# A change to a kernel

A Trainium2 kernel in Tile for eight cores. Each change is traced through the code before it is run; then its result is given, and at the end why.

## The inputs

From the reference program:

~~~python
D_MODEL = 1024
BATCH = 1
SEQ = 512
DEPTH = 1
PLE_DIM = 256
CONV_CH = 512
CONV_WIDTH = 31
ATTN_HEADS = 4
ATTN_HD = 64
ATTN_VD = 2 * ATTN_HD
ATTN_QK = ATTN_HEADS * 2 * ATTN_HD
ATTN_W = ATTN_HEADS * ATTN_VD
POOL_CH = 512
POOL_WINDOWS = (2, 4, 8, 16)
POOL_GROUPS = 4
POOL_GC = POOL_CH // POOL_GROUPS
N_BRANCH = 3
D_FF = 4 * D_MODEL
REL_BUCKETS = 32
REL_MAX_DIST = 128
Q_BLOCK = 128
EPS = 1e-6
IN_SPLITS = (CONV_CH, CONV_CH, ATTN_QK, ATTN_QK, ATTN_W, POOL_CH, N_BRANCH * D_MODEL)
D_IN = CONV_CH * 2 + ATTN_QK * 2 + ATTN_W + POOL_CH + N_BRANCH * D_MODEL
kernel_name = "hybrid_gated_conv_diffattn_pool_block"
_drawn_inputs = setup_float32
def setup_float32(seed: int = 0) -> dict:
    key = jax.random.key(0)
    ks = jax.random.split(key, 32)
    f32 = jnp.float32
    def nrm(k, shape, fan_in):
        return jax.random.normal(k, shape, f32) * (fan_in ** -0.5)
    def gain(k, shape):
        return 1.0 + 0.05 * jax.random.normal(k, shape, f32)
    def small(k, shape):
        return 0.02 * jax.random.normal(k, shape, f32)
    L = DEPTH
    return {
        "x": jax.random.normal(ks[0], (BATCH, SEQ, D_MODEL), f32),
        "p": jax.random.normal(ks[1], (DEPTH, BATCH, SEQ, PLE_DIM), f32),
        "rel_bias": 0.5 * jax.random.normal(ks[2], (REL_BUCKETS, ATTN_HEADS), f32),
        "g_pre_mix": gain(ks[3], (L, D_MODEL)),
        "w_in": nrm(ks[4], (L, D_MODEL, D_IN), D_MODEL),
        "conv_dw_w": nrm(ks[5], (L, CONV_WIDTH, 1, CONV_CH), CONV_WIDTH),
        "conv_dw_b": small(ks[6], (L, CONV_CH)),
        "conv_ln_g": gain(ks[7], (L, CONV_CH)),
        "conv_ln_b": small(ks[8], (L, CONV_CH)),
        "w_conv_out": nrm(ks[9], (L, CONV_CH, D_MODEL), CONV_CH),
        "lam_p": 0.1 * jax.random.normal(ks[10], (L, 4, ATTN_HD), f32),
        "subln_g": gain(ks[11], (L, ATTN_VD)),
        "w_attn_out": nrm(ks[12], (L, ATTN_W, D_MODEL), ATTN_W),
        "pool_w": nrm(ks[13], (L, POOL_GROUPS, POOL_GC, POOL_GC), POOL_GC),
        "pool_scale": gain(ks[14], (L, POOL_CH)),
        "w_pool_out": nrm(ks[15], (L, POOL_CH, D_MODEL), POOL_CH),
        "w_out": nrm(ks[16], (L, D_MODEL, D_MODEL), D_MODEL),
        "g_post_mix": gain(ks[17], (L, D_MODEL)),
        "g_pre_mlp": gain(ks[18], (L, D_MODEL)),
        "w_mlp_in": nrm(ks[19], (L, D_MODEL, D_FF), D_MODEL),
        "w_mlp_out": nrm(ks[20], (L, D_FF, D_MODEL), D_FF),
        "g_post_mlp": gain(ks[21], (L, D_MODEL)),
        "w_ple_proj": nrm(ks[22], (L, PLE_DIM, D_MODEL), PLE_DIM),
        "w_ple_gate": nrm(ks[23], (L, D_MODEL, D_MODEL), D_MODEL),
    }
def setup_float32(seed=0):
    import zlib
    import numpy as np
    out = dict(_drawn_inputs(seed))
    spreads = {}
    factors = {'conv_dw_b': 3.995, 'conv_ln_g': 2.897, 'conv_ln_b': 8.0}
    for name, (base, spread) in spreads.items():
        noise = np.random.default_rng([zlib.crc32(name.encode()), seed]).standard_normal(out[name].shape)
        drawn = base * np.exp(spread * noise) if base else spread * noise
        out[name] = __import__('jax').numpy.asarray(drawn.astype(out[name].dtype))
    for name, factor in factors.items():
        out[name] = (out[name] * factor).astype(out[name].dtype)
    return out
def setup_inputs():
    return {k: jnp.asarray(v).astype(jnp.bfloat16) for k, v in setup_float32(0).items()}
~~~

## The kernel

This version passes the check below.

~~~python
import ml_dtypes
import numpy as np
import concourse.tile as tile
from concourse import bass, mybir
from concourse.libnrt import PhysicalAddress, get_dma_mask_from_physical
from concourse.replica_groups import logical_to_physical_core_id
BF = mybir.dt.bfloat16
F = mybir.dt.float32
A = mybir.AluOpType
AF = mybir.ActivationFunctionType
AX = mybir.AxisListType
S = 512
D = 1024
EPS = 1e-6
ALL = ("core_a", "core_b", "hbm")
OFF_CA, OFF_CB, OFF_Q, OFF_K, OFF_V, OFF_PU, OFF_GL = 0, 512, 1024, 1536, 2048, 2560, 3072
def input_shard_spec():
    return {
        "x": (None, ALL, None),
        "p": (None, None, ALL, None),
        "rel_bias": (None, ("core_a", "core_b")),
        "pool_scale": (None, ("core_a", "core_b")),
        "conv_dw_w": (None, None, None, ALL),
        "conv_dw_b": (None, ALL),
        "w_mlp_in": (None, None, ALL),
        "w_mlp_out": (None, ALL, None),
    }
def _bucket(n):
    if n < 16:
        return n
    v = np.float32(np.log(np.float32(n) / np.float32(16))) / np.float32(np.log(128 / 16)) * np.float32(16)
    return min(16 + int(v), 31)
def _constants():
    bf = ml_dtypes.bfloat16
    a = np.zeros((128, 704), np.float32)
    a[:, 0:128] = np.eye(128)
    for p in range(128):
        a[p, 128 + p // 2 * 2] = 1.0
        a[p, 129 + p // 2 * 2] = 1.0
        a[p, 256 + p % 64] = 0.5
    for i in range(384):
        d = 255 - i
        if d >= 0:
            a[_bucket(d), 320 + i] += 1.0
            a[31, 320 + i] -= 1.0
        else:
            a[32, 320 + i] = -1e30
    c = np.zeros((128, 384), np.float32)
    c[:, 0:128] = np.eye(128)[::-1]
    for p in range(128):
        c[p, 128 + p % 64] = 1.0
        c[p, 256 + 64 + p % 64] = 1.0
    bands = np.zeros((8, 128, 272), np.float32)
    for core in range(8):
        w = 2 ** (core // 2 + 1)
        for t in range(128):
            for tp in range(max(0, t - w + 1), t + 1):
                bands[core, tp, t] = 1.0 / w
                bands[core, tp, 144 + t] = 1.0 / min(t + 1, w)
            bands[core, t, t] -= 1.0
            bands[core, t, 144 + t] -= 1.0
        for t in range(16):
            for tp in range(128):
                if tp >= 128 + t - w + 1:
                    bands[core, tp, 128 + t] = 1.0 / w
    return a.astype(bf), c.astype(bf), bands.astype(bf)
def kernel(tc, ins, outs):
    nc = tc.nc
    V, SC, PE, GP, SY = nc.vector, nc.scalar, nc.tensor, nc.gpsimd, nc.sync
    out = outs[0]
    groups = [list(range(8))]
    a_np, c_np, bands_np = _constants()
    a_dr = nc.inline_tensor(a_np, name="csta")
    c_dr = nc.inline_tensor(c_np, name="cstb")
    bands_dr = nc.inline_tensor(bands_np, name="bands")
    hank = nc.dram_tensor("hankel", [1, 384], BF, kind="Internal")
    sync_dep = mybir.DependencyInfo(mybir.DependencyClass.Sync, mybir.DependencyReason.DATA)
    with tc.sbuf_pool(name="sb", bufs=1) as sb, tc.psum_pool(name="ps", bufs=8) as ps:
        def bank(nm, dt=F):
            return ps.tile([128, 512 if dt == F else 1024], dt, name=nm, tag="bk")
        def T(nm, shape, dt=BF, **kw):
            return sb.tile(shape, dt, name=nm, **kw)
        def tmp(nm):
            return sb.tile([128, 512], F, name=nm, tag="tmp", bufs=3)
        h_src = [T(f"hs{i}", [128, 128]) for i in range(4)]
        h_all = [T(f"ha{i}", [128, 8, 128]) for i in range(4)]
        g_src, g_all = [T(f"gs{i}", [128, 8, 64]) for i in range(3)], T("g_all", [128, 8, 192])
        u_src, u_all = T("u_src", [128, 8, 64]), T("u_all", [128, 8, 64])
        p_src, p_all = T("p_src", [128, 8, 64]), T("p_all", [128, 8, 64])
        o_src, o_all = T("o_src", [128, 8, 64]), T("o_all", [128, 8, 64])
        x1_src = [T(f"x1s{i}", [128, 128]) for i in range(4)]
        x1_all = [T(f"x1a{i}", [128, 8, 128]) for i in range(4)]
        f_src = [T(f"fs{i}", [128, 8, 128 if i < 3 else 64]) for i in range(5)]
        f_all = [T(f"fa{i}", [128, 8, 128 if i < 3 else 64]) for i in range(5)]
        y_src = [T(f"ys{i}", [128, 256]) for i in range(2)]
        y_all = [T(f"ya{i}", [128, 8, 256]) for i in range(2)]
        recv = [*h_all, g_all, u_all, p_all, o_all, *x1_all, *f_all, *y_all]
        with tc.collective(replica_groups=groups, shared_outs=[r[:] for r in recv], sems=len(recv) + 3) as cc, tc.manual_schedule():
            sems = list(cc.sems)
            def a2a(dst, src):
                sem = sems.pop()
                inc = cc.remote_dma_broadcast_einops(dst[:], src, remote_sem=sem, rearrange="R p S f -> S p R f")
                cc.wait_inc(sem, inc, acquire=[dst[:]])
            def gather(dst, src):
                sem = sems.pop()
                inc = cc.remote_dma_broadcast_einops(dst[:], src, remote_sem=sem, repeat="R p f -> S p R f")
                cc.wait_inc(sem, inc, acquire=[dst[:]])
            def memset(nm, shape, v, dt=BF):
                t = T(nm, shape, dt)
                V.memset(t[:], v)
                return t
            b3 = lambda ap, k: ap.rearrange("p (k t) -> p k t", k=k)
            bc = lambda ap, k: ap.unsqueeze(1).to_broadcast([128, k, 64])
            bt = lambda ap, k: ap.unsqueeze(2).to_broadcast([128, k, 64])
            xo, gpre, csa, oh = T("xo", [128, 512]), T("gpre", [128, 512]), T("csa", [128, 320]), T("oh", [33, 384])
            SY.dma_start(out=xo[:], in_=ins["x"][0].rearrange("t (h c) -> (t h) c", h=2))
            SC.dma_start(out=csa[:], in_=a_dr[:, 0:320])
            SY.dma_start(out=gpre[:], in_=bass.AP(ins["g_pre_mix"], 0, [[0, 64], [512, 2], [1, 512]]))
            pid = SY.partition_id()
            ident, e2, e2h = csa[:, 0:128], csa[:, 128:256], csa[:, 256:320]
            eh = memset("eh", [128, 2], -0.5, F)
            first = T("first", [128, 1], F)
            SC.activation(first[:], eh[:, 0:1], AF.Exp)
            SC.dma_start(out=oh[:], in_=a_dr[0:33, 320:704])
            up = memset("up", [128, 544], 0.0)
            rel = memset("rel", [33, 1], 1.0)
            taps = memset("taps", [16, 128], 0.0)
            rows = memset("rows", [64, 128], 0.0)
            GP.dma_start(out=rel[0:32, :], in_=ins["rel_bias"][:, :])
            GP.dma_start(out=taps[0:16, 0:64], in_=ins["conv_dw_w"][0, 0:31:2, 0, :])
            GP.dma_start(out=taps[0:15, 64:128], in_=ins["conv_dw_w"][0, 1:31:2, 0, :])
            w_in = ins["w_in"][0].rearrange("(k p) f -> p k f", p=128)
            w_in6 = w_in[:, :, 0:3072].rearrange("p k (c f) -> p k c f", c=6)
            wqk, wc = T("wqk", [128, 8, 2, 64]), T("wc", [128, 8, 2, 64])
            wvp, wgl = T("wvp", [128, 8, 192]), T("wgl", [128, 8, 384])
            cst, bands, hsb = T("cst", [128, 384]), T("bands_sb", [128, 272]), T("hsb", [128, 256])
            anti, e_even, e_odd = cst[:, 0:128], cst[:, 128:256], cst[:, 256:384]
            for i in range(2):
                SY.dma_start(out=wqk[:, :, i, :], in_=w_in6[:, :, 2 + i, bass.ds(pid * 64, 64)])
            for i in range(2):
                SY.dma_start(out=wc[:, :, i, :], in_=w_in6[:, :, i, bass.ds(pid * 64, 64)])
            warm = bank("warm")
            def heat(n):
                for _ in range(n):
                    PE.matmul(warm[:], lhsT=up[:, 0:128], rhs=up[:, 0:512], start=True, stop=True)
            heat(5)
            npow = [0]
            def power(o, i, n, scale=None, after=None):
                npow[0] += 1
                rows_ = o.shape[0]
                v = T(f"pw{npow[0]}", [128, n], F)
                if scale is None:
                    V.tensor_scalar(v[0:rows_, :], i, EPS, None, op0=A.add)
                else:
                    V.tensor_scalar(v[0:rows_, :], i, scale, EPS, op0=A.mult, op1=A.add)
                GP.tensor_tensor(o, v[0:rows_, :], eh[0:rows_, 0:n], op=A.pow)
                if after is not None:
                    V.tensor_scalar(o, o, after, None, op0=A.mult)
            xsq, msh = T("xsq", [128, 512]), T("msh", [128, 1], F)
            SC.activation(xsq[:], xo[:], AF.Square, scale=1.0 / 32, accum_out=msh[:])
            pairf = T("pairf", [128, 128], F)
            V.tensor_copy(pairf[:], e2)
            ms_ps = bank("ms_ps")
            PE.matmul(ms_ps[:, 0:1], lhsT=pairf[:], rhs=msh[:], start=True, stop=True)
            rsx = T("rsx", [128, 1], F)
            power(rsx[:], ms_ps[:, 0:1], 1)
            xg = T("xg", [128, 512])
            V.tensor_tensor(xg[:], xo[:], gpre[:], op=A.mult)
            dgx = T("dgx", [128, 128])
            V.tensor_scalar(dgx[:], ident, rsx[:], None, op0=A.mult)
            heat(1)
            b_ps = bank("b_ps")
            PE.matmul(b_ps[0:1, 0:384], lhsT=rel[:], rhs=oh[:], start=True, stop=True)
            b_row = T("b_row", [1, 384])
            SC.copy(b_row[:], b_ps[0:1, 0:384])
            SC.dma_start(out=hank[:, :], in_=b_row[:])
            ht_ps = bank("ht_ps")
            for c in range(4):
                PE.matmul(ht_ps[:, c * 128:(c + 1) * 128], lhsT=xg[:, c * 128:(c + 1) * 128], rhs=dgx[:], start=True, stop=True)
            for c in range(4):
                src = ht_ps[:, c * 128:(c + 1) * 128].rearrange("p (t h) -> p h t", h=2)
                dst = h_src[c][:].rearrange("p (h t) -> p h t", h=2)
                if c % 2:
                    SC.copy(dst, src)
                else:
                    hs_ins = V.tensor_copy(dst, src)
            for c in range(4):
                gather(h_all[c], h_src[c][:])
            h_of = lambda k: h_all[k % 4][:, :, (k // 4) * 64:(k // 4) * 64 + 64]
            korder = (0, 4, 1, 5, 2, 6, 3, 7)
            ld = SY.dma_start(out=cst[:], in_=c_dr[:, :])
            tc.add_manual_dep(ld.ins, hs_ins.ins.name, sync_dep, reason="exchanges first")
            SY.dma_start(out=hsb[:], in_=bass.AP(hank, 0, [[1, 128], [1, 256]]))
            SY.dma_start(out=wvp[:, :, 128:192], in_=w_in6[:, :, 5, bass.ds(pid * 64, 64)])
            w_last = SY.dma_start(out=wvp[:, :, 0:128], in_=w_in[:, :, bass.ds((pid // 2) * 128 + OFF_V, 128)])
            pw = T("pw", [64, 128])
            SY.dma_start(out=pw[:], in_=ins["pool_w"][0].rearrange("g c d -> (g c) d")[bass.ds(pid * 64, 64), :])
            SY.dma_start(out=bands[:], in_=bands_dr[bass.ds(pid, 1), :, :].rearrange("a p f -> (a p) f"))
            spot, r0 = {}, 0
            for nm in ("conv_dw_b", "conv_ln_g", "conv_ln_b", "pool_scale", "subln_g", "g_post_mix", "g_pre_mlp", "g_post_mlp"):
                if nm == "conv_dw_b":
                    n = 1
                    GP.dma_start(out=rows[0:1, 0:64], in_=ins[nm][0:1, :])
                else:
                    n = ins[nm].shape[1] // 128
                    GP.dma_start(out=rows[r0:r0 + n, :], in_=ins[nm][0].rearrange("(k p) -> k p", p=128))
                spot[nm] = (r0, r0 + n)
                r0 += n
            lamp = T("lamp", [128, 4, 64])
            GP.dma_start(out=lamp[:].rearrange("p a b -> p (a b)"),
                         in_=ins["lam_p"][0].rearrange("a b -> (a b)").unsqueeze(0).partition_broadcast(128).rearrange("p a f -> p (a f)"))
            p_own = T("p_own", [64, 256])
            for t in y_all:
                GP.memset(t[:], 0.0)
            flight = [w_last]
            def held(ins_, n=3):
                if len(flight) >= n:
                    tc.add_manual_dep(ins_.ins, flight[-n].ins.name, sync_dep, reason="keep the DMA queue short")
                flight.append(ins_)
            def load_w(nm, src, kt, n, step):
                w = T(nm, [128, kt, n])
                v = src.rearrange("(k p) f -> p k f", p=128)
                for i in range(0, kt, step):
                    held(SY.dma_start(out=w[:, i:i + step, :], in_=v[:, i:i + step, :]))
                return w
            v_gl = w_in[:, :, bass.ds(pid * 384 + OFF_GL, 384)]
            for i in range(0, 8, 2):
                held(SY.dma_start(out=wgl[:, i:i + 2, :], in_=v_gl[:, i:i + 2, :]), 4)
            wpo = load_w("wpo", ins["w_pool_out"][0], 4, D, 1)
            wco = load_w("wco", ins["w_conv_out"][0], 4, D, 1)
            wao = load_w("wao", ins["w_attn_out"][0], 4, D, 1)
            wo = T("wo", [128, 8, D])
            wo_v = ins["w_out"][0].rearrange("(k p) f -> p k f", p=128)
            wo_pieces = [(kk, i * 256) for kk in (0, 4) for i in range(4)]
            def load_wo(pieces, after=None, n=3):
                for kk, c in pieces:
                    ld = SY.dma_start(out=wo[:, kk:kk + 4, c:c + 256], in_=wo_v[:, kk:kk + 4, c:c + 256])
                    if after is not None:
                        tc.add_manual_dep(ld.ins, after.ins.name, sync_dep, reason="exchanges first")
                    after = None
                    held(ld, n)
            load_wo(wo_pieces[:4])
            w2, wpp, wpg = T("w2", [128, 4, D]), T("wpp", [128, 2, D]), T("wpg", [128, 8, D])
            wpg_v = ins["w_ple_gate"][0].rearrange("(k p) f -> p k f", p=128)
            def load_gate(r, n=3):
                for k in r:
                    held(SY.dma_start(out=wpg[:, k, :], in_=wpg_v[:, k, :]), n)
            def load_rest(after):
                w2_v = ins["w_mlp_out"][0].rearrange("(k p) f -> p k f", p=128)
                for k in (4, 6):
                    ld = SY.dma_start(out=w1[:, k:k + 2, :], in_=w1_v[:, k:k + 2, :])
                    if k == 4:
                        tc.add_manual_dep(ld.ins, after.ins.name, sync_dep, reason="exchanges first")
                    held(ld)
                for k in range(4):
                    held(SY.dma_start(out=w2[:, k, :], in_=w2_v[:, k, :]))
                load_gate(range(2, 8))
            qT, kT = memset("qT", [128, S], 0.0), memset("kT", [128, S], 0.0)
            neg512, ones1 = memset("neg512", [128, 128], -1.0 / 512), memset("ones1", [128, 128], 1.0)
            c512, c128 = memset("c512", [128, 1], 1.0 / 512), memset("c128", [128, 1], 1.0 / 128)
            onesh = memset("onesh", [64, 128], 0.5)
            c4096, c1024 = memset("c4096", [128, 1], 1.0 / 4096), memset("c1024", [128, 1], 1.0 / 1024)
            heat(2)
            tp_ps = bank("tp_ps", BF)
            PE.transpose(tp_ps[:, 0:16], taps[:], ident[0:16, 0:16])
            wt = T("wt", [128, 16], F)
            V.tensor_copy(wt[:], tp_ps[:, 0:16])
            dg = T("dg", [128, 16, 64])
            V.tensor_tensor(dg[:], e2h.unsqueeze(1).to_broadcast([128, 16, 64]),
                            wt[:].unsqueeze(2).to_broadcast([128, 16, 64]), op=A.mult)
            xT_ps = bank("xT_ps", BF)
            for c in range(4):
                PE.transpose(xT_ps[:, c * 128:(c + 1) * 128], xo[:, c * 128:(c + 1) * 128], ident)
            xT = T("xT", [128, 512])
            V.tensor_copy(xT[:].rearrange("p (h c t) -> p c h t", h=2, c=4), xT_ps[:, 0:512].rearrange("p (c t h) -> p c h t", h=2, c=4))
            heat(2)
            def block(t, w, m0, m1, r):
                for i in r:
                    PE.matmul(t[:], lhsT=w[:, korder[i], m0:m1], rhs=h_of(korder[i]), start=i == 0, stop=i == 7)
            wqk_f, wc_f = wqk[:].rearrange("p k c f -> p k (c f)"), wc[:].rearrange("p k c f -> p k (c f)")
            qk, cab = bank("qk"), bank("cab")
            for w, t, r in ((wqk_f, qk, (0, 2)), (wc_f, cab, (0, 2)), (wqk_f, qk, (2, 4)), (wc_f, cab, (2, 4)), (wqk_f, qk, (4, 8))):
                block(t, w, 0, 128, range(*r))
            SC.activation(qT[0:64, :], qk[0:64, :], AF.Copy, scale=0.125)
            V.tensor_copy(kT[0:64, :], qk[64:128, :])
            block(cab, wc_f, 0, 128, range(4, 8))
            nm, pr, sm, rc, dgi, s_ps = {}, {}, {}, {}, {}, {}
            def scores(i):
                n = (i + 1) * 128
                s_ps[i] = s = bank("s_ps")
                PE.matmul(s[:, 0:n], lhsT=qT[:, i * 128:(i + 1) * 128], rhs=kT[:, 0:n], start=True, stop=False)
                if i:
                    PE.matmul(s[:, n - 256:n], lhsT=anti, rhs=hsb[:], start=False, stop=True)
                else:
                    PE.matmul(s[:, 0:128], lhsT=anti, rhs=hsb[:, 128:256], start=False, stop=True)
            def rowmax(i):
                n = (i + 1) * 128
                nm[i] = T(f"nm{i}", [128, 1], F)
                V.tensor_reduce(nm[i][:], s_ps[i][:, 0:n], axis=AX.X, op=A.max, negate=True)
            def expo(i):
                n = (i + 1) * 128
                pr[i], sm[i] = T(f"pr{i}", [128, n]), T(f"sm{i}", [128, 1], F)
                SC.activation(pr[i][:], s_ps[i][:, 0:n], AF.Exp, bias=nm[i][:], accum_out=sm[i][:])
            def recip(i):
                rc[i], dgi[i] = T(f"rc{i}", [128, 1], F), T(f"dg{i}", [128, 128])
                V.reciprocal(rc[i][:], sm[i][:])
                V.tensor_scalar(dgi[i][:], ident, rc[i][:], None, op0=A.mult)
            for i in (3, 2, 1, 0):
                scores(i)
            cth = T("cth", [64, S])
            SC.activation(cth[:], cab[64:128, :], AF.Tanh, scale=0.5)
            rowmax(3)
            expo(3)
            V.scalar_tensor_tensor(up[0:64, 30:542], cth[:], 1.0, cab[0:64, :], op0=A.add, op1=A.mult)
            V.tensor_copy(up[64:128, 29:541], up[0:64, 30:542])
            for i in (2, 1, 0):
                rowmax(i)
                expo(i)
                recip(i + 1)
            vp = T("vp", [128, 4, 192])
            vps = {}
            def vp_mm(t):
                vps[t] = bank("vp_ps")
                for i, k in enumerate(korder):
                    for hh in range(2):
                        PE.matmul(vps[t][hh * 64:hh * 64 + 64, 0:192], lhsT=h_of(k)[:, 2 * t + hh, :], rhs=wvp[:, k, :], start=i == 0, stop=i == 7)
            vp_mm(0)
            rt_ps = bank("rt_ps", BF)
            PE.transpose(rt_ps[:, 0:64], rows[:], ident[0:64, 0:64])
            vp_mm(1)
            recip(0)
            cols = T("cols", [128, 64], F)
            V.tensor_copy(cols[:], rt_ps[:, 0:64])
            V.tensor_copy(vp[:, 0, :], vps[0][:, 0:192])
            V.tensor_copy(vp[:, 1, :], vps[1][:, 0:192])
            col = lambda nm: cols[:, spot[nm][0]:spot[nm][1]]
            cv = bank("cv")
            for j in range(16):
                h2 = (j % 2) * 64
                PE.matmul(cv[h2:h2 + 64, :], lhsT=dg[:, j, :], rhs=up[:, 2 * j:2 * j + 512], start=j < 2, stop=j >= 14)
            SC.activation(u_src[:].rearrange("p s t -> p (s t)"), cv[:], AF.Identity, bias=col("conv_dw_b"))
            a2a(u_all, u_src[:])
            lngh, g08 = T("lngh", [128, 8], F), T("g08", [128, 1], F)
            V.tensor_scalar(lngh[:], cols[:, spot["conv_ln_g"][0]:spot["conv_ln_b"][1]], 0.5, None, op0=A.mult)
            V.tensor_scalar(g08[:], col("subln_g"), 0.8, None, op0=A.mult)
            lprod, lsum = T("lprod", [128, 2, 64], F), T("lsum", [128, 2], F)
            V.tensor_tensor(lprod[:], lamp[:, 0:4:2, :], lamp[:, 1:4:2, :], op=A.mult)
            V.reduce_sum(lsum[:], lprod[:], axis=AX.X)
            lexp, nlam = T("lexp", [128, 2], F), T("nlam", [128, 1], F)
            SC.activation(lexp[:], lsum[:], AF.Exp)
            V.tensor_scalar(nlam[:], lexp[:, 1:2], lexp[:, 0:1], -0.2, op0=A.subtract, op1=A.add)
            pts, pt = {}, {}
            def p_mm(i):
                pts[i] = bank("pt_ps")
                for j in range(i + 1):
                    PE.matmul(pts[i][:, j * 128:(j + 1) * 128], lhsT=pr[i][:, j * 128:(j + 1) * 128], rhs=dgi[i][:], start=True, stop=True)
            def p_ev(i):
                n = (i + 1) * 128
                pt[i] = T(f"pt{i}", [128, n])
                if i % 2:
                    SC.copy(pt[i][:], pts[i][:, 0:n])
                else:
                    V.tensor_copy(pt[i][:], pts[i][:, 0:n])
            o_ps = bank("o_ps")
            def pv(i):
                for j in range(i + 1):
                    PE.matmul(o_ps[:, i * 128:(i + 1) * 128], lhsT=vp[:, j, 0:128], rhs=pt[i][:, j * 128:(j + 1) * 128], start=j == 0, stop=j == i)
            p_mm(3)
            p_ev(3)
            vp_mm(2)
            V.tensor_copy(vp[:, 2, :], vps[2][:, 0:192])
            p_mm(2)
            p_ev(2)
            vp_mm(3)
            V.tensor_copy(vp[:, 3, :], vps[3][:, 0:192])
            p_mm(1)
            p_ev(1)
            p_mm(0)
            p_ev(0)
            pv(2)
            pv(1)
            pv(0)
            pv(3)
            usum = T("usum", [128, 64])
            with nc.allow_low_precision("mean operand"):
                V.tensor_reduce(usum[:], u_all[:].rearrange("p r t -> p t r"), axis=AX.X, op=A.add)
            V.tensor_copy(o_src[:].rearrange("p s t -> p (s t)"), o_ps[:])
            a2a(o_all, o_src[:])
            pp = bank("pp")
            for j in range(4):
                bd = bands[:, 0:128] if j else bands[:, 144:272]
                PE.matmul(pp[0:64, j * 128:(j + 1) * 128], lhsT=vp[:, j, 128:192], rhs=bd, start=True, stop=j == 0)
                if j:
                    PE.matmul(pp[0:64, j * 128:j * 128 + 16], lhsT=vp[:, j - 1, 128:192], rhs=bands[:, 128:144], start=False, stop=True)
            p_mix = T("p_mix", [64, 512])
            SC.copy(p_mix[:], pp[0:64, :])
            def bcast(nm, r, by=None):
                d = T(nm + "_d", [64, 64])
                V.tensor_scalar(d[:], ident[0:64, 0:64], r, None, op0=A.mult)
                t = bank(nm)
                PE.matmul(t[:, 0:64], lhsT=by[:] if by is not None else ones1[0:64, :], rhs=d[:], start=True, stop=True)
                return t[:, 0:64]
            gl = {}
            def gate_mm(i, r):
                if i not in gl:
                    gl[i] = bank("gl")
                block(gl[i], wgl, i * 128, (i + 1) * 128, r)
            def gate_act(i):
                act = SC.activation(g_src[i][:], gl[i][:].rearrange("p (s t) -> p s t", s=8), AF.Tanh, scale=0.5)
                sem, dst = sems.pop(), g_all[:, :, i * 64:(i + 1) * 64]
                inc = cc.remote_dma_broadcast_einops(dst, g_src[i][:], remote_sem=sem, rearrange="R p S f -> S p R f")
                cc.wait_inc(sem, inc, acquire=[dst])
                return act
            gate_mm(0, range(4))
            p2 = bank("p2")
            PE.matmul(p2[:], lhsT=pw[:], rhs=p_mix[:], start=True, stop=True)
            SC.activation(p_src[:].rearrange("p s t -> p (s t)"), p2[:], AF.Copy, scale=col("pool_scale"))
            a2a(p_all, p_src[:])
            xc = bank("xc")
            for i in range(4):
                o = xc[:, i * 64:(i + 1) * 64]
                PE.matmul(o, lhsT=e_even, rhs=u_all[:, 2 * i, :], start=True, stop=False)
                PE.matmul(o, lhsT=e_odd, rhs=u_all[:, 2 * i + 1, :], start=False, stop=False)
                PE.matmul(o, lhsT=neg512[:], rhs=usum[:], start=False, stop=True)
            sqc, xcs = T("sqc", [128, 256]), T("xcs", [128, 256], F)
            SC.activation(sqc[:], xc[:, 0:256], AF.Square)
            V.tensor_tensor(b3(xcs[:], 4), b3(xc[:, 0:256], 4), bt(lngh[:, 0:4], 4), op=A.mult)
            gate_mm(0, range(4, 8))
            gate_act(0)
            va = bank("va")
            for i in range(4):
                PE.matmul(va[0:64, 0:1], lhsT=sqc[:, i * 64:(i + 1) * 64], rhs=c512[:], start=i == 0, stop=i == 3)
            rv = T("rv", [64, 1], F)
            power(rv[:], va[0:64, 0:1], 1)
            oc, osq = T("oc", [128, 256], F), T("osq", [128, 256])
            V.scalar_tensor_tensor(b3(oc[:], 4), o_all[:, 1:8:2, :], nlam[:], o_all[:, 0:8:2, :], op0=A.mult, op1=A.add)
            SC.activation(osq[:], oc[:], AF.Square)
            gate_mm(1, range(8))
            gate_act(1)
            rvb = bcast("rvb", rv[:])
            os_ps = bank("os_ps")
            for j in range(2):
                PE.matmul(os_ps[:, j:j + 1], lhsT=osq[:, j * 128:(j + 1) * 128], rhs=c128[:], start=True, stop=True)
            z, zt, cs = T("z", [128, 256]), T("zt", [128, 256]), T("cs", [128, 256])
            V.tensor_tensor(b3(z[:], 4), b3(xcs[:], 4), bc(rvb, 4), op=A.mult)
            ors, od = T("ors", [128, 2], F), T("od", [128, 2, 128])
            power(ors[:], os_ps[:, 0:2], 2)
            for i in range(4):
                V.tensor_scalar(z[:, i * 64:(i + 1) * 64], z[:, i * 64:(i + 1) * 64], lngh[:, 4 + i:5 + i], None, op0=A.add)
            SC.activation(zt[:], z[:], AF.Tanh)
            for j in range(2):
                V.tensor_scalar(od[:, j, :], ident, ors[:, j:j + 1], None, op0=A.mult)
            gate_mm(2, range(8))
            load_wo(wo_pieces[4:], gate_act(2), 4)
            held(SY.dma_start(out=p_own[:], in_=ins["p"][0, 0]), 4)
            w1 = T("w1", [128, 8, 512])
            w1_v = ins["w_mlp_in"][0].rearrange("(k p) f -> p k f", p=128)
            for k in (0, 2):
                held(SY.dma_start(out=w1[:, k:k + 2, :], in_=w1_v[:, k:k + 2, :]), 4)
            wpp_v = ins["w_ple_proj"][0].rearrange("(k p) f -> p k f", p=128)
            for k in range(2):
                held(SY.dma_start(out=wpp[:, k, :], in_=wpp_v[:, k, :]), 4)
            load_gate(range(2), 4)
            gates = g_all[:].rearrange("p r f -> p (r f)")
            pms = T("pms", [128, 256])
            V.tensor_tensor(b3(pms[:], 4), p_all[:, 0:8:2, :], p_all[:, 1:8:2, :], op=A.add)
            V.scalar_tensor_tensor(cs[:], zt[:], 1.0, z[:], op0=A.add, op1=A.mult)
            ob_ps = bank("ob_ps")
            PE.matmul(ob_ps[:, 0:256], lhsT=ones1[:], rhs=od[:].rearrange("p h t -> p (h t)"), start=True, stop=True)
            on = T("on", [128, 256])
            V.scalar_tensor_tensor(on[:], oc[:], g08[:], ob_ps[:, 0:256], op0=A.mult, op1=A.mult)
            def project(t, w, act, kt, r=range(8), d0=0):
                for d in r:
                    for k in range(kt):
                        PE.matmul(t[:, (d - d0) * 64:(d - d0 + 1) * 64], lhsT=w[:, k, d * 128:(d + 1) * 128], rhs=act[:, k * 64:(k + 1) * 64], start=k == 0, stop=k == kt - 1)
            yp, ya, yc = [None, None], [None, None], [None, None]
            m1, m2, m3, mg = [T(n, [128, 512]) for n in ("m1", "m2", "m3", "mg")]
            for i in range(2):
                r, sl = range(4 * i, 4 * i + 4), slice(i * 256, i * 256 + 256)
                yp[i], ya[i], yc[i] = bank("yp"), bank("ya"), bank("yc")
                project(yp[i], wpo, pms, 4, r, 4 * i)
                project(ya[i], wao, on, 4, r, 4 * i)
                project(yc[i], wco, cs, 4, r, 4 * i)
                g2 = gates[:, 1024 + i * 256:1280 + i * 256]
                if i:
                    yps = T("yps", [128, 256])
                    SC.copy(yps[:], yp[i][:, 0:256])
                    GP.tensor_tensor(m2[:, sl], g2, yps[:], op=A.mult)
                    GP.tensor_tensor(m2[:, sl], m2[:, sl], yps[:], op=A.add)
                else:
                    V.scalar_tensor_tensor(m2[:, sl], g2, 1.0, yp[i][:, 0:256], op0=A.add, op1=A.mult)
                V.scalar_tensor_tensor(m3[:, sl], gates[:, 512 + i * 256:768 + i * 256], 1.0, ya[i][:, 0:256], op0=A.add, op1=A.mult)
                V.scalar_tensor_tensor(m1[:, sl], gates[:, i * 256:256 + i * 256], 1.0, yc[i][:, 0:256], op0=A.add, op1=A.mult)
                last, first_ = (m2, m1) if i else (m1, m2)
                V.tensor_tensor(m3[:, sl], m3[:, sl], first_[:, sl], op=A.add)
                V.tensor_tensor(mg[:, sl], last[:, sl], m3[:, sl], op=A.add)
            mo, ss = [bank(f"mo{q}") for q in range(4)], bank("ss")
            msq, mgp = T("msq", [128, 512]), tmp("mgp")
            def mo_stat(q):
                for k in (2 * q, 2 * q + 1):
                    PE.matmul(ss[0:64, 0:1], lhsT=msq[:, k * 64:(k + 1) * 64], rhs=c4096[:], start=k == 0, stop=k == 7)
            def mo_mm(q, ks):
                for k in ks:
                    for d in (2 * q, 2 * q + 1):
                        PE.matmul(mo[q][:, (d % 2) * 64:(d % 2) * 64 + 64], lhsT=wo[:, k, d * 128:(d + 1) * 128], rhs=mg[:, k * 64:(k + 1) * 64], start=k == 0 and d % 2 == 0, stop=k == 7 and d % 2 == 1)
            def w1_gain(r):
                for k in r:
                    V.tensor_scalar(w1[:, k, :], w1[:, k, :], col("g_pre_mlp")[:, k:k + 1], None, op0=A.mult)
            for q in range(4):
                mo_mm(q, range(4))
            for q in range(4):
                mo_mm(q, range(4, 8))
                sl = slice(q * 128, q * 128 + 128)
                SC.activation(msq[:, sl], mo[q][:, 0:128], AF.Square)
                V.tensor_tensor(b3(mgp[:, sl], 2), b3(mo[q][:, 0:128], 2), bt(col("g_post_mix")[:, 2 * q:2 * q + 2], 2), op=A.mult)
                if q:
                    mo_stat(q - 1)
            mo_stat(3)
            r1 = T("r1", [64, 1], F)
            power(r1[:], ss[0:64, 0:1], 1)
            warm = bank("warm")
            pt_p = bank("pt_p", BF)
            for k in range(2):
                PE.transpose(pt_p[:, k * 64:(k + 1) * 64], p_own[:, k * 128:(k + 1) * 128], ident[0:64, 0:64])
            heat(3)
            r1b = bcast("r1b", r1[:], onesh)
            heat(3)
            t1, x1sq = tmp("t1"), T("x1sq", [128, 512])
            blk = lambda t, k: t[k // 2][:, (k % 2) * 64:(k % 2) * 64 + 64]
            pT, pjs, c1 = T("pT", [128, 128]), T("pjs", [128, 512]), tmp("c1")
            SC.copy(pT[:], pt_p[:, 0:128])
            pj = bank("pj")
            for k in range(2):
                for hh in range(2):
                    PE.matmul(pj[hh * 64:hh * 64 + 64, :], lhsT=pT[:, k * 64:(k + 1) * 64], rhs=wpp[:, k, hh * 512:(hh + 1) * 512], start=k == 0, stop=k == 1)
            for i in range(4):
                sl = slice(i * 128, (i + 1) * 128)
                V.tensor_tensor(b3(t1[:, sl], 2), b3(mgp[:, sl], 2), bc(r1b, 2), op=A.mult)
                x1_ins = V.tensor_tensor(x1_src[i][:], t1[:, sl], xT[:, sl], op=A.add)
                gather(x1_all[i], x1_src[i][:])
                if i == 2:
                    w1_gain(range(0, 2))
            load_rest(x1_ins)
            w1_gain(range(2, 4))
            SC.activation(pjs[:], pj[:], AF.Copy, scale=0.5)
            x1g = tmp("x1g")
            def x1_gate(r):
                for k in r:
                    for hh in range(2):
                        PE.matmul(x1g_ps[hh * 64:hh * 64 + 64, :], lhsT=blk(x1_src, k), rhs=wpg[:, k, hh * 512:(hh + 1) * 512], start=k == 0, stop=k == 7)
            x1g_ps = bank("x1g_ps")
            x1_gate(range(2))
            x1t_ps, s2 = bank("x1t_ps", BF), bank("s2")
            for k in range(8):
                hh = (k // 4) * 64
                PE.transpose(x1t_ps[hh:hh + 64, (k % 4) * 128:(k % 4 + 1) * 128], blk(x1_src, k), ident)
            for i in range(4):
                SC.activation(x1sq[:, i * 128:(i + 1) * 128], x1_src[i][:], AF.Square)
            V.tensor_tensor(c1[:], x1t_ps[:, 0:512], pjs[:], op=A.add)
            w1_gain(range(4, 8))
            a_sb = T("a_sb", [128, 4, 512])
            hid = [bank(f"hid{b}") for b in range(4)]
            def h_mm(b, k):
                rhs = x1_all[k // 2][:, :, (k % 2) * 64:(k % 2) * 64 + 64]
                PE.matmul(hid[b][:], lhsT=w1[:, k, b * 128:(b + 1) * 128], rhs=rhs, start=k == 0, stop=k == 7)
            for k in range(4):
                for b in range(4):
                    h_mm(b, k)
            for b in range(4):
                for k in range(4, 8):
                    h_mm(b, k)
                rl = sb.tile([128, 512], BF, name="rl", bufs=2)
                SC.activation(rl[:], hid[b][:], AF.Relu)
                V.tensor_tensor(a_sb[:, b, :], rl[:], rl[:], op=A.mult)
            for k in range(8):
                for hh in (0, 64):
                    PE.matmul(s2[hh:hh + 64, 0:1], lhsT=x1sq[:, k * 64:(k + 1) * 64], rhs=c1024[:], start=k == 0, stop=k == 7)
            v2, e3 = T("v2", [128, 1], F), T("e3", [128, 1], F)
            V.tensor_scalar(v2[:], s2[:, 0:1], EPS, None, op0=A.add)
            V.scalar_tensor_tensor(e3[:], v2[:], EPS, v2[:], op0=A.mult, op1=A.mult)
            fsq, fg = T("fsq", [128, 512]), T("fg", [128, 512])
            fsum = {}
            pieces = ((0, 1), (2, 3), (4, 5), (6,), (7,))
            def f_mm(d):
                i = min(d // 2, 3) + (d == 7)
                o = (d - pieces[i][0]) * 64
                for h2 in range(2 if d == 7 else 1):
                    sl = slice(h2 * 256, h2 * 256 + 256) if d == 7 else slice(0, 512)
                    n = (sl.stop - sl.start) // 64
                    fp = bank("fp")
                    for k in range(4):
                        PE.matmul(fp[:, 0:n * 64], lhsT=w2[:, k, d * 128:(d + 1) * 128], rhs=a_sb[:, k, sl], start=k == 0, stop=k == 3)
                    dst = f_src[i][:, sl.start // 64:sl.stop // 64, o:o + 64]
                    src = fp[:, 0:n * 64].rearrange("p (s t) -> p s t", s=n)
                    if d in (1, 3) or (d == 7 and h2 == 0):
                        V.tensor_copy(dst, src)
                    else:
                        SC.copy(dst, src)
                if d == pieces[i][-1]:
                    a2a(f_all[i], f_src[i][:])
            fst = {}
            def f_red(i):
                n = 64 * len(pieces[i])
                if i < 4:
                    t = T("fsum", [128, 128], F, bufs=2)
                    V.tensor_reduce(t[:, 0:n], f_all[i][:].rearrange("p r f -> p f r"), axis=AX.X, op=A.add)
                else:
                    t = bank("fsum")
                    for r in range(8):
                        PE.matmul(t[:, 0:n], lhsT=ident, rhs=f_all[i][:, r, :], start=r == 0, stop=r == 7)
                fst[i] = t
            def f_post(i):
                n, o, t = 64 * len(pieces[i]), pieces[i][0] * 64, fst[i]
                SC.activation(fsq[:, o:o + n], t[:, 0:n], AF.Square)
                V.tensor_tensor(b3(fg[:, o:o + n], n // 64), b3(t[:, 0:n], n // 64), bt(col("g_post_mlp")[:, pieces[i][0]:pieces[i][-1] + 1], n // 64), op=A.mult)
            def f_stat(i):
                for k in pieces[i]:
                    for hh in (0, 64):
                        PE.matmul(s3[hh:hh + 64, 0:1], lhsT=fsq[:, k * 64:(k + 1) * 64], rhs=c1024[:], start=k == 0, stop=k == 7)
            def f_gate(i, halves=(0, 1)):
                for q in halves:
                    for k in pieces[i]:
                        for hh in range(2):
                            c = hh * 512 + q * 256
                            PE.matmul(fgg[q][hh * 64:hh * 64 + 64, 0:256], lhsT=fg[:, k * 64:(k + 1) * 64], rhs=wpg[:, k, c:c + 256], start=k == 0, stop=k == 7)
            def f_tr(i):
                for k in pieces[i]:
                    hh = (k // 4) * 64
                    PE.transpose(fgt[hh:hh + 64, (k % 4) * 128:(k % 4 + 1) * 128], fg[:, k * 64:(k + 1) * 64], ident)
            def f_use(i):
                f_stat(i)
                f_gate(i)
                f_tr(i)
            for d in range(4):
                f_mm(d)
            f_red(0)
            f_mm(4)
            f_post(0)
            f_mm(5)
            f_red(1)
            f_mm(6)
            f_post(1)
            f_mm(7)
            s3, fgg, fgt = bank("s3"), [bank("fgg0"), bank("fgg1")], bank("fgt", BF)
            f_use(0)
            f_use(1)
            x1_gate(range(2, 4))
            f_red(2)
            f_post(2)
            f_red(3)
            f_post(3)
            f_red(4)
            f_post(4)
            f_stat(2)
            f_tr(2)
            f_stat(3)
            f_tr(3)
            f_gate(2)
            f_stat(4)
            v3, r3 = T("v3", [128, 1], F), T("r3", [128, 1], F)
            V.tensor_scalar(v3[:], s3[:, 0:1], e3[:], None, op0=A.add)
            GP.tensor_tensor(r3[:], v3[:], eh[:, 0:1], op=A.pow)
            f_tr(4)
            x1_gate(range(4, 8))
            for q in range(2):
                SC.copy(x1g[:, q * 256:(q + 1) * 256], x1g_ps[:, q * 256:(q + 1) * 256])
                for i in (3, 4):
                    f_gate(i, (q,))
            pre, gt, pr2, x2 = tmp("pre"), T("gt", [128, 512]), T("pr2y", [128, 512]), T("x2", [128, 512])
            fs_ = m3
            hv = [slice(0, 256), slice(256, 512)]
            for i, sl in enumerate(hv):
                SC.activation(fs_[:, sl], fgt[:, sl], AF.Copy, scale=r3[:])
                GP.tensor_tensor(x2[:, sl], fs_[:, sl], c1[:, sl], op=A.add)
                V.scalar_tensor_tensor(pre[:, sl], fgg[i][:, 0:256], r3[:], x1g[:, sl], op0=A.mult, op1=A.add)
            ov = out[0].rearrange("(r t) (h n) -> h t r n", t=64, h=2)
            for i, sl in enumerate(hv):
                SC.activation(gt[:, sl], pre[:, sl], AF.Tanh, scale=0.5)
                V.tensor_tensor(pr2[:, sl], gt[:, sl], pjs[:, sl], op=A.mult)
                V.tensor_tensor(y_src[i][:], pr2[:, sl], x2[:, sl], op=A.add)
            y_sems = [sems.pop() for _ in range(2)]
            for arm in tc.SwitchCoreId([mybir.EngineType.Pool], n=256):
                me = arm.logical % 8
                core = [PhysicalAddress.from_phys(logical_to_physical_core_id(arm.logical - me + r, arm.node_id_4), node_id=arm.node_id_4) for r in range(8)]
                masks = [get_dma_mask_from_physical(c.phys, core[0].phys) for c in core]
                for i in range(2):
                    if me:
                        cc.remote_dma(y_all[i][:, me, :], y_src[i][:], remote_sem=y_sems[i], pid=core[0].pnc, routing_id=core[0].rid, dma_engine_mask=masks[me])
                    else:
                        cc.wait_inc(y_sems[i], sum(bin(m).count("1") for m in masks[1:]), acquire=[y_all[i][:]])
            for i, sl in enumerate(hv):
                for hh in range(2):
                    GP.dma_start(out=out[0, 0:64, hh * 512 + sl.start:hh * 512 + sl.stop], in_=y_src[i][hh * 64:hh * 64 + 64, :])
            for i, sl in enumerate(hv):
                for hh in range(2):
                    (SC if hh else SY).dma_start(out=ov[hh][:, 1:8, sl], in_=y_all[i][hh * 64:hh * 64 + 64, 1:8, :])
~~~

## The check

Each version is built for the chip and then run in the instruction-level simulator with its race detector on. The run must end, and the outputs must be finite and agree with the reference within bounds. A version can fail by a data race, a semaphore race, a deadlock, NaN or inf, wrong values, a read of memory that it has not written, or a refusal by the build. The simulator fills memory that was never written with NaN and refuses most reads of bytes that still belong to an earlier tile. Tile gives a tile its slot at its first write; tiles of one tag take their slots in the order in which the code first writes them, while other ready work may be reordered; a deadlock over slots is found when the kernel is built.

## Change 1, to the kernel above

~~~diff
--- before.py
+++ after.py
@@ -258,7 +258,7 @@
             qT, kT = memset("qT", [128, S], 0.0), memset("kT", [128, S], 0.0)
             neg512, ones1 = memset("neg512", [128, 128], -1.0 / 512), memset("ones1", [128, 128], 1.0)
             c512, c128 = memset("c512", [128, 1], 1.0 / 512), memset("c128", [128, 1], 1.0 / 128)
-            onesh = memset("onesh", [64, 128], 0.5)
+            c1024b, ones_f, eps4 = memset("c1024b", [128, 128], 1.0 / 1024), memset("ones_f", [128, 1], 1.0, F), memset("eps4", [128, 1], 4 * EPS, F)
             c4096, c1024 = memset("c4096", [128, 1], 1.0 / 4096), memset("c1024", [128, 1], 1.0 / 1024)
             heat(2)
             tp_ps = bank("tp_ps", BF)
@@ -279,11 +279,11 @@
                     PE.matmul(t[:], lhsT=w[:, korder[i], m0:m1], rhs=h_of(korder[i]), start=i == 0, stop=i == 7)
             wqk_f, wc_f = wqk[:].rearrange("p k c f -> p k (c f)"), wc[:].rearrange("p k c f -> p k (c f)")
             qk, cab = bank("qk"), bank("cab")
-            for w, t, r in ((wqk_f, qk, (0, 2)), (wc_f, cab, (0, 2)), (wqk_f, qk, (2, 4)), (wc_f, cab, (2, 4)), (wqk_f, qk, (4, 8))):
+            for w, t, r in ((wqk_f, qk, (0, 2)), (wc_f, cab, (0, 2)), (wqk_f, qk, (2, 8))):
                 block(t, w, 0, 128, range(*r))
             SC.activation(qT[0:64, :], qk[0:64, :], AF.Copy, scale=0.125)
             V.tensor_copy(kT[0:64, :], qk[64:128, :])
-            block(cab, wc_f, 0, 128, range(4, 8))
+            block(cab, wc_f, 0, 128, range(2, 8))
             nm, pr, sm, rc, dgi, s_ps = {}, {}, {}, {}, {}, {}
             def scores(i):
                 n = (i + 1) * 128
@@ -452,6 +452,8 @@
                 V.tensor_scalar(od[:, j, :], ident, ors[:, j:j + 1], None, op0=A.mult)
             gate_mm(2, range(8))
             load_wo(wo_pieces[4:], gate_act(2), 4)
+            lnx = T("lnx", [128, 1], F)
+            SC.activation(lnx[:], ones_f[:], AF.Ln)
             held(SY.dma_start(out=p_own[:], in_=ins["p"][0, 0]), 4)
             w1 = T("w1", [128, 8, 512])
             w1_v = ins["w_mlp_in"][0].rearrange("(k p) f -> p k f", p=128)
@@ -475,30 +477,27 @@
                         PE.matmul(t[:, (d - d0) * 64:(d - d0 + 1) * 64], lhsT=w[:, k, d * 128:(d + 1) * 128], rhs=act[:, k * 64:(k + 1) * 64], start=k == 0, stop=k == kt - 1)
             yp, ya, yc = [None, None], [None, None], [None, None]
             m1, m2, m3, mg = [T(n, [128, 512]) for n in ("m1", "m2", "m3", "mg")]
+            ys = [[T(f"prj{n}{i}", [128, 256]) for i in range(2)] for n in "pac"]
             for i in range(2):
                 r, sl = range(4 * i, 4 * i + 4), slice(i * 256, i * 256 + 256)
                 yp[i], ya[i], yc[i] = bank("yp"), bank("ya"), bank("yc")
-                project(yp[i], wpo, pms, 4, r, 4 * i)
-                project(ya[i], wao, on, 4, r, 4 * i)
-                project(yc[i], wco, cs, 4, r, 4 * i)
-                g2 = gates[:, 1024 + i * 256:1280 + i * 256]
-                if i:
-                    yps = T("yps", [128, 256])
-                    SC.copy(yps[:], yp[i][:, 0:256])
-                    GP.tensor_tensor(m2[:, sl], g2, yps[:], op=A.mult)
-                    GP.tensor_tensor(m2[:, sl], m2[:, sl], yps[:], op=A.add)
-                else:
-                    V.scalar_tensor_tensor(m2[:, sl], g2, 1.0, yp[i][:, 0:256], op0=A.add, op1=A.mult)
-                V.scalar_tensor_tensor(m3[:, sl], gates[:, 512 + i * 256:768 + i * 256], 1.0, ya[i][:, 0:256], op0=A.add, op1=A.mult)
-                V.scalar_tensor_tensor(m1[:, sl], gates[:, i * 256:256 + i * 256], 1.0, yc[i][:, 0:256], op0=A.add, op1=A.mult)
-                last, first_ = (m2, m1) if i else (m1, m2)
-                V.tensor_tensor(m3[:, sl], m3[:, sl], first_[:, sl], op=A.add)
-                V.tensor_tensor(mg[:, sl], last[:, sl], m3[:, sl], op=A.add)
+                for t, w, act, o in ((yp[i], wpo, pms, ys[0][i]), (ya[i], wao, on, ys[1][i]), (yc[i], wco, cs, ys[2][i])):
+                    project(t, w, act, 4, r, 4 * i)
+                    SC.copy(o[:], t[:, 0:256])
+            for i in range(3):
+                g_i = g_all[:, :, i * 64:(i + 1) * 64]
+                V.tensor_scalar(g_i, g_i, 1.0, None, op0=A.add)
+            for i in range(2):
+                sl = slice(i * 256, i * 256 + 256)
+                for m, o, t in ((m2, 1024, ys[0][i]), (m3, 512, ys[1][i]), (m1, 0, ys[2][i])):
+                    V.tensor_tensor(m[:, sl], gates[:, o + i * 256:o + 256 + i * 256], t[:], op=A.mult)
+                V.tensor_tensor(m3[:, sl], m3[:, sl], m2[:, sl], op=A.add)
+                V.tensor_tensor(mg[:, sl], m1[:, sl], m3[:, sl], op=A.add)
             mo, ss = [bank(f"mo{q}") for q in range(4)], bank("ss")
             msq, mgp = T("msq", [128, 512]), tmp("mgp")
             def mo_stat(q):
                 for k in (2 * q, 2 * q + 1):
-                    PE.matmul(ss[0:64, 0:1], lhsT=msq[:, k * 64:(k + 1) * 64], rhs=c4096[:], start=k == 0, stop=k == 7)
+                    PE.matmul(ss[:, 0:64], lhsT=c1024b[:], rhs=msq[:, k * 64:(k + 1) * 64], start=k == 0, stop=k == 7)
             def mo_mm(q, ks):
                 for k in ks:
                     for d in (2 * q, 2 * q + 1):
@@ -516,14 +515,14 @@
                 if q:
                     mo_stat(q - 1)
             mo_stat(3)
-            r1 = T("r1", [64, 1], F)
-            power(r1[:], ss[0:64, 0:1], 1)
+            lnv, r1b = T("lnv", [128, 64], F), T("r1b", [128, 64], F)
+            SC.activation(lnv[:], ss[:, 0:64], AF.Ln, bias=eps4[:])
+            SC.activation(r1b[:], lnv[:], AF.Exp, scale=-0.5)
             warm = bank("warm")
             pt_p = bank("pt_p", BF)
             for k in range(2):
                 PE.transpose(pt_p[:, k * 64:(k + 1) * 64], p_own[:, k * 128:(k + 1) * 128], ident[0:64, 0:64])
             heat(3)
-            r1b = bcast("r1b", r1[:], onesh)
             heat(3)
             t1, x1sq = tmp("t1"), T("x1sq", [128, 512])
             blk = lambda t, k: t[k // 2][:, (k % 2) * 64:(k % 2) * 64 + 64]
@@ -535,7 +534,7 @@
                     PE.matmul(pj[hh * 64:hh * 64 + 64, :], lhsT=pT[:, k * 64:(k + 1) * 64], rhs=wpp[:, k, hh * 512:(hh + 1) * 512], start=k == 0, stop=k == 1)
             for i in range(4):
                 sl = slice(i * 128, (i + 1) * 128)
-                V.tensor_tensor(b3(t1[:, sl], 2), b3(mgp[:, sl], 2), bc(r1b, 2), op=A.mult)
+                V.tensor_tensor(b3(t1[:, sl], 2), b3(mgp[:, sl], 2), bc(r1b[:], 2), op=A.mult)
                 x1_ins = V.tensor_tensor(x1_src[i][:], t1[:, sl], xT[:, sl], op=A.add)
                 gather(x1_all[i], x1_src[i][:])
                 if i == 2:
@@ -558,6 +557,7 @@
                 SC.activation(x1sq[:, i * 128:(i + 1) * 128], x1_src[i][:], AF.Square)
             V.tensor_tensor(c1[:], x1t_ps[:, 0:512], pjs[:], op=A.add)
             w1_gain(range(4, 8))
+            SC.activation(lnx[:], ones_f[:], AF.Tanh)
             a_sb = T("a_sb", [128, 4, 512])
             hid = [bank(f"hid{b}") for b in range(4)]
             def h_mm(b, k):
~~~

### Trace

1. The diff, hunk by hunk.
- Constants: `onesh` [64,128] goes. `c1024b` [128,128] BF, `ones_f` and `eps4` [128,1] F come in.
- Projection order: `qk` and `cab` each run as chunks (0,2) and (2,8).
- `lnx` [128,1] F gets an `AF.Ln` of `ones_f`, after `gate_act(2)`.
- Merge: six tiles `prjp0`..`prjc1` are filled by `SC.copy`. `g_all` gets 1.0 added in place, the products read those tiles, and `yps` and the GP ops go.
- Statistic: `ss[:, 0:64]` is written with `c1024b` as lhsT.
- `r1`, `power` and the `r1b` bank give way to `lnv` and an SBUF `r1b`.
- `bc(r1b[:], 2)` reads the SBUF tile.
- `lnx` is rewritten with `AF.Tanh` before the `hid` banks.

2. Are the chunked groups still complete? `block` uses `start=i == 0, stop=i == 7`. `qk` gets i=0,1, then 2..7. `cab` gets i=0,1, then 2..7 after the `qT`/`kT` evacuations. Each index occurs once, and `qk` and `cab` are separate banks, so one group's start cannot clear the other's bits. `qT` reads `qk` after its i=7. The `cab` readers, `cth` and `up`, come after the last `block`. The inputs `h_all[k % 4]` are acquired by `gather` before any block. No wait on another core is added. The sums are unchanged.

3. Who writes the new constants? `memset` writes all of `c1024b`, `ones_f` and `eps4` long before use. `-1.0/512` neighbours aside, 1/1024 is a power of two and exact in bf16. `onesh` was read only by the removed `bcast("r1b", r1[:], onesh)`. The remaining call, `bcast("rvb", rv[:])`, takes `ones1`. `c4096` remains written and unread, which harms nothing.

4. Is `Ln` fed something bad? `lnx` is Ln(1.0)=0, and later tanh(1.0). Nothing reads it. Both writes are on ScalarE, with the same bytes, and Tile orders the pair. By the Trainium skill's page on activation LUTs, Ln and Tanh live in named sets, and the back end puts a load before any activation that needs one, so a set switch costs time and not values.

5. Do the six projection tiles hold what the products read? Trip i=0: r=0..3, `project(yp[0], wpo, ...)` fills columns 0..255 of the bank, and `SC.copy(o[:], t[:, 0:256])` copies them to `prjp0`. Then `prja0` and `prjc0` follow. Trip i=1: d=4..7 with d0=4, again columns 0..255, to `prjp1`, `prja1`, `prjc1`. The product loop pairs m2 with offset 1024 and `ys[0]` (pool), m3 with 512 and `ys[1]` (attention), m1 with 0 and `ys[2]` (conv). These are the same pairs as the removed lines. The name `o` is a tile in the first loop and an integer in the second, and neither leaks into the other. VectorE reads two SBUF inputs, both from partition 0, so the quadrant hazard does not apply.

6. Is the in-place add on `g_all` ordered against remote writes and complete? `g_all[:, :, i*64:(i+1)*64]` for i=0,1,2 are exactly the `dst` slices that `gate_act(i)` acquires with `cc.wait_inc(sem, inc, acquire=[dst])`. Each slice receives one exchange only, and the three together cover all 192 columns of each rank. `gates` index b*64 with b=3r+i, so a 256-column read such as `gates[:, 0:256]` touches blocks 0..3, all three i. All three adds come first in code and on the same engine, and Tile's overlap tracking supplies the read-after-write wait that the Trainium skill's VectorE page demands. Each element gets 1.0 once. The bf16 rounding of 1+tanh is about 2^-9 relative, on top of the rounding tanh already had. The size of the error stays that of the other bf16 intermediates.

7. Does the new norm equal the old? Old: `ss`=M/4 with M the mean of `mo` squared, because c4096 sums over 1024 channels. Then r1=(M/4+eps)^-0.5, times 0.5 by `onesh`, which is (M+4eps)^-0.5. New: every row p of `ss[:, 0:64]` sums `msq[:, t]`/1024 over k=0..7, giving M per token. Then `Ln` with bias `eps4`=4e-6, and `Exp` with scale -0.5, give (M+4eps)^-0.5. The two are identical. M is positive, so the logarithm is finite. The k=0 start comes in `mo_stat(0)` at q=1, and the k=7 stop in the final `mo_stat(3)`, in a bank no other group shares. The output [128,64] in PSUM comes from lhsT [128,128] and rhs [128,64], both bf16 and legal.

8. Is the `r1b` consumer legal? `bc(r1b[:], 2)` gives [128,2,64] with step 0, from SBUF fp32, against `mgp` fp32. `SC.activation` writes every one of its 128x64 elements. Its name is distinct from `rvb` and `rvb_d`.

9. Can the PSUM tag run dry or form a cycle? One bank, the former `r1b`, disappears, and no bank is added. At the merge, six banks `yp/ya/yc` are live, each freed by one SC copy that precedes the `mo` writes. `mo0..3`, `ss`, `warm`, `pt_p` and `pj` are eight at most. `ss` is now released by `lnv` on ScalarE, which depends on the matmuls of `mo_stat(3)`, all ahead of it. `heat` writes `warm` and is read by nothing. `x1g_ps` outlives more than eight later allocations in the old code as well, so slots come from whichever is free, and the shifted count leaves no tile waiting on a later one. Same-bank reads by SC and V are serialised by Tile.

10. Does the semaphore count stand? No `sems.pop()` is added or removed, and the removed GP ops carried no manual wait.

11. Does SBUF hold it? Bytes per partition, 32 B granules. Sources and receive tiles 56320; inputs and constants to `rows` 5056 (61376); first weights 13312 (74688); `cst`, `bands`, `hsb` 1824 (76512); `xsq` to `b_row` 3584 (80096); `pw`, `lamp`, `p_own` 1280 (81376); the large weights 69632 (151008); `qT` to `onesh` 2816 (153824); `wt`, `dg`, `xT` 3136 (156960); attention 8704 (165664); `cols` to `p_mix` 1920 (167584); norm tiles 5248 (172832); `w1` 8192 (181024); `pms`, `on`, `m*`, `yps` 5632 (186656); `msq`, `tmp` 7168 (193824); `r1b_d` 128, `x1sq`, `pT`, `pjs` 2304 (196256); `a_sb`, `rl` 6144 (202400); `fsq`, `fg`, `fsum` 3072 (205472); final 3072 (208544). With 37 small tiles, 1184, the old total is 209728. Change: six tiles +3072, `yps` -512, `lnv` and `r1b` +512, three small ones +96, `r1`, its `power` tile and `r1b_d` -192, `c1024b` for `onesh` 0. The sum is +2976, giving 212704. The Trainium skill's SBUF page gives about 208 KiB usable, so only about a hundred bytes remain. Whether the builder reserves anything more is not printed.

12. Weighing. No fault was found in ordering, values or operand rules. The riskiest new access is the in-place write to the received `g_all`, closed by `cc.wait_inc(sem, inc, acquire=[dst])`. The remaining doubt is the thin space margin of step 11, which would show as a build refusal. The forecast is that the version passes.

Verdict before the run: it passes the check (chance of passing: 81 in 100).

### Result

The version passed the check.

## Why change 1 passed

A near version deadlocked:

~~~text
concourse.bass_interp.DeadlockException: Deadlock detected!
Tile ya0_661 (needed by I-701, InstTensorCopy from kernel.py::486) is waiting for a slot of tag 'ya0' (without tag= or offset=, a tile's tag is its name) of pool 'sb' (bufs=1); all of that tag's slots are held by ya0_138.
If the tiles on a line above must be live at the same time, raise bufs= for their tag or give some of them another tag.
Core 0, ins I-718, InstTensorCopy from kernel.py::486 deadlocked waiting for instruction I-701, InstTensorCopy from kernel.py::486 to start in instruction I-718
[cut]
~~~

From that version to this one:

~~~diff
--- before.py
+++ after.py
@@ -478,5 +478,5 @@
             yp, ya, yc = [None, None], [None, None], [None, None]
             m1, m2, m3, mg = [T(n, [128, 512]) for n in ("m1", "m2", "m3", "mg")]
-            ys = [[T(f"y{n}{i}", [128, 256]) for i in range(2)] for n in "pac"]
+            ys = [[T(f"prj{n}{i}", [128, 256]) for i in range(2)] for n in "pac"]
             for i in range(2):
                 r, sl = range(4 * i, 4 * i + 4), slice(i * 256, i * 256 + 256)
~~~

The easiest place to break was the naming of the six new projection tiles. By the message's rule, a tile without `tag=` or `offset=` takes its name as its tag. In pool `sb`, with `bufs=1` and no `bufs=` of the tile's own, that tag has one slot.

The passing line is `ys = [[T(f"prj{n}{i}", [128, 256]) for i in range(2)] for n in "pac"]`. It makes `prjp0` to `prjc1`, and no other `T(...)` call uses those names.

The near version built `f"y{n}{i}"`, which for `n="a"` gives `ya0` and `ya1`. Those are already the names of the receive tiles in `y_all = [T(f"ya{i}", [128, 8, 256]) for i in range(2)]`. `for t in y_all: GP.memset(t[:], 0.0)` writes them early, so they hold their slots by then, and the output DMAs at the very end still read them. So the slot of tag `ya0` stays held until after the projections, while `SC.copy(o[:], t[:, 0:256])` needs it to go on. The message names this: `ya0_661`, needed by I-701, waits for the slot held by `ya0_138`.

The bank tile `ya` never clashes: it lies in the PSUM pool under tag `bk`. The rest holds: `g_all` is raised by 1.0 once per element before the products, and the `Ln`/`Exp` pair gives the same (M+4·EPS)^-0.5.

On a chip. No chip run of this version is shown, and a pass in the simulator leaves that open.

The trace in hindsight. The forecast was right, but no step compared the six `prj` names with the other `sb` names. Step 8 made that check only for `r1b`, and only against `rvb` and `rvb_d`. Steps 5, 6 and 7 carried the verdict on values.

Step 6 is false on one number: "2^-9 relative". bf16 spacing in [1,2) is 2^-7, so rounding 1+tanh can cost up to 2^-8.

The space sum recounts to 209728, then +2976, giving 212704. The build's acceptance shows that the kernel fits, whatever further reserve step 11 left open. Step 9's claim that "slots come from whichever is free" leaves no waiting tile was argued without walking the later banks; the passing build settles it too.

To carry over. When a change adds tiles whose names are built by an f-string in a `bufs=1` pool, expand every name and compare it with all other names in that pool, above all those of tiles that stay live to the end.
